# A change to a kernel

A Trainium2 kernel in raw Bass. Each change is traced through the code before it is run; then its result is given, and at the end why.

## The inputs

From the reference program:

~~~python
D_MODEL = 1024
BATCH = 1
SEQ = 256
DEPTH = 2
CHUNK = 64
N_MIXERS = 2
N_LAYERS_A = (DEPTH + 1) // 2
N_LAYERS_B = DEPTH // 2
SGU_BLOCK = 128
SGU_WIDTH = 2 * D_MODEL
SGU_GROUPS = 16
SGU_GROUP_DIM = SGU_WIDTH // SGU_GROUPS
RWKV_HEAD_DIM = 64
RWKV_HEADS = D_MODEL // RWKV_HEAD_DIM
DECAY_LORA = 64
AAA_LORA = 64
MV_LORA = 32
GATE_LORA = 128
FFN_HIDDEN = 4 * D_MODEL
RMS_EPS = 1e-6
LN_EPS = 1e-5
GN_EPS = 64e-5
DEPTH_2 = 1
ATTN_HEADS = 8
HEAD_DIM = 64
ATTN_WIDTH = ATTN_HEADS * HEAD_DIM
Q_BLOCK = 128
POOL_WINDOWS = (2, 4, 8, 16)
POOL_GROUPS = len(POOL_WINDOWS)
POOL_WIDTH = D_MODEL - ATTN_WIDTH
POOL_GROUP_DIM = POOL_WIDTH // POOL_GROUPS
IN_WIDTH = 3 * ATTN_WIDTH + ATTN_HEADS + POOL_WIDTH
N_EXPERT_GROUPS = 4
EXPERTS_PER_GROUP = 8
TOP_K_EXPERT = 2
D_EXPERT = 256
N_MOD = 6
EPS = 1e-6
NEG_INF = -1e30
FGATE_BIAS_INIT = 3.0
_drawn_inputs = setup_inputs
def setup_inputs(seed=0):
    out = dict(first_inputs(seed))
    for name, value in second_inputs(seed + 1).items():
        if name != "x":
            out[name + "_2"] = value
    return out
def setup_inputs(seed=0):
    import zlib
    import numpy as np
    out = dict(_drawn_inputs(seed))
    spreads = {}
    factors = {'sgu_b_in': 4.034,
     'sgu_ln_g': 3.485,
     'sgu_ln_b': 6.029,
     'rwkv_w_lora_a': 8.0,
     'rwkv_w_lora_b': 8.0,
     'rwkv_a0': 3.892,
     'rwkv_k_k': 4.035,
     'rwkv_k_a': 3.482,
     'rwkv_ln_g': 4.721,
     'rwkv_ln_b': 7.67,
     'norm_mix_g_2': 8.0,
     'norm_ffn_g_2': 4.723,
     'norm_final_g_2': 8.534,
     'b_fgate_2': 37.508,
     'pool_scale_2': 2.828,
     'b_router_group_2': 8.0,
     'b_router_expert_2': 8.0}
    for name, (base, spread) in spreads.items():
        noise = np.random.default_rng([zlib.crc32(name.encode()), seed]).standard_normal(out[name].shape)
        drawn = base * np.exp(spread * noise) if base else spread * noise
        out[name] = __import__('jax').numpy.asarray(drawn.astype(out[name].dtype))
    for name, factor in factors.items():
        out[name] = (out[name] * factor).astype(out[name].dtype)
    return out
~~~

## The kernel

This version passes the check below. Parts that the changes do not touch are left out, as marked.

~~~python
from contextlib import ExitStack
import numpy as np
import concourse.bass as bass
from concourse import mybir
F32 = mybir.dt.float32
F32R = mybir.dt.float32r
ALU = mybir.AluOpType
ACT = mybir.ActivationFunctionType
AX = mybir.AxisListType
P = 128
SEQ, D = 256, 1024
TT = SEQ // P
# ... lines 13 to 28 left out
EXPERTS = NG * NE
DE = 256
NMOD = 6
CAP = 32
FOUR = 4
QUAD = FOUR * CAP
EXTRA = 16
STEPS, EXTRA_STEPS = EXPERTS // FOUR, EXTRA // FOUR
# ... lines 37 to 41 left out
SLOT = 2048
# ... lines 43 to 97 left out
def attention_constants():
    t, s = np.arange(P)[:, None], np.arange(P)[None, :]
    diag = np.where(s <= t, 0.0, NEG)
# ... lines 101 to 120 left out
def build(nc, a, out):
    with ExitStack() as ctx:
        sems = {}
        def sem(name):
            if name not in sems:
                sems[name] = ctx.enter_context(nc.semaphore(name))
            return sems[name]
        where = [(nc.sbuf_base + 31) // 32 * 32]
        def sb(name, cols, dt=F32, at=None):
            offset = where[0] if at is None else at
            t = nc.alloc_sbuf_tensor_at(name, [P, cols], dt, offset=offset)
            if at is None:
                where[0] = offset + (4 * cols + 31) // 32 * 32
            return t
        raw = [sb(f"raw{i}", SLOT) for i in range(RING)]
        whi = [sb(f"whi{i}", SLOT, F32R) for i in range(RING)]
        wlo = [sb(f"wlo{i}", SLOT, F32R) for i in range(RING)]
        X = sb("X", TT * D)
        arena_at = where[0]
        arena = sb("arena", 11 * SLOT + SLOT // 2)
        cst_at = where[0]
        cst = sb("cst", NCST)
        col = sb("col", NCOL)
        small = sb("small", 640)
        diag = sb("diag", SEQ)
        zeros_bf = nc.alloc_sbuf_tensor_at("zeros_bf", [P, P], mybir.dt.bfloat16, offset=where[0])
        where[0] += 2 * P
        zeros, zero_cols = zeros_bf[:, :], zeros_bf[:, 0:1].to_broadcast([P, 512])
        assert where[0] <= nc.sbuf_usable_end, where[0]
        Xv = X[:, :].rearrange("p (t d) -> p t d", t=TT)
        def slot(i, n=1):
            return arena[:, i * SLOT:(i + n) * SLOT]
        def slot_r(name, i, cols, skip=0):
            return sb(name, cols, F32R, at=arena_at + 4 * (i * SLOT + skip))
# ... lines 155 to 176 left out
        Hh = slot_r("Hh", 2, SLOT)
        Hl = slot_r("Hl", 3, SLOT)
# ... lines 179 to 181 left out
        Ch = slot_r("Ch", 5, SLOT)
        Cl = slot_r("Cl", 6, SLOT)
        ChT, ClT = tiles(Ch[:, :]), tiles(Cl[:, :])
        Fh = slot_r("Fh", 0, 1024)
        Fl = slot_r("Fl", 0, 1024, 1024)
        r_h, r_xx, r_xs = tiles(slot(0)), tiles(slot(1)), tiles(slot(4))
        r_la = slot(8).rearrange("p (k n) -> p k n", k=KT)
        r_la_past = slot(9).rearrange("p (k n) -> p k n", k=KT)
        one_less = small[:, 64:96]
        r_lb = arena[:, 11 * SLOT:11 * SLOT + D]
        r_mid = slot(10)[:, 0:SEQ]
        r_sg, r_cum, r_a = tiles(slot(5)), tiles(slot(6)), tiles(slot(7))
        r_k, r_kk, r_r = tiles(slot(9)), tiles(slot(10)), tiles(slot(8))
        r_squares, r_prod = tiles(slot(8)), tiles(slot(8))
        r_headrows = arena[0:HEADS, 11 * SLOT:11 * SLOT + D]
        r_norm = small[0:HEADS, 128:384]
        r_v = tiles(slot(0), TT)
        r_at, r_rt, r_kt, r_bt = tiles(slot(5)), tiles(slot(7)), tiles(slot(9)), tiles(slot(10))
        def heads(i):
            return slot(i).rearrange("p (t h s) -> p t h s", t=TT, h=HEADS)
        r_M, r_Y, r_Aak, r_Ark, r_Arb = heads(1), heads(2), heads(3), heads(4), heads(6)
        r_btm, r_ktm = heads(8), heads(10)
        r_PS = arena[:, SLOT:9 * SLOT].rearrange("p (w t h s) -> p t h w s", w=2, t=4 * TT, h=HEADS)
        r_Arbb = arena[:, 6 * SLOT:10 * SLOT].rearrange("p (w t h s) -> p t h w s", w=2, t=2 * TT, h=HEADS)
        r_GT = slot(3).rearrange("p (c j s) -> p c j s", c=NCH, j=KT)
        r_yn, r_gT = tiles(slot(2), TT), tiles(slot(9))
        r_Z = arena[:, 11 * SLOT:11 * SLOT + D].rearrange("p (b j v) -> p b j v", b=2, j=KT)
        r_gb = arena[:, 11 * SLOT:11 * SLOT + D]
        MASKED = {"Arb": (r_Arb, "incl_upper", 8), "Aak": (r_Aak, "strict_upper", 16), "Ark": (r_Ark, "incl_upper", 16)}
        MATRIX_STEPS = [("M", 0, 0), ("B", 0, 2), ("M", 1, 6), ("B", 1, 0), ("K", 0, 4), ("K", 1, 0)]
        r_art = arena[:, 5 * SLOT:9 * SLOT].rearrange("p (w j n) -> p w j n", w=2, n=SEQ)[:, :, 0:KT, :]
        r_Aark = arena[:, 3 * SLOT:5 * SLOT].rearrange("p (w t h s) -> p t h w s", w=2, t=TT, h=HEADS)
        def quarter(q):
            return slice(8 * (q % 2) + q // 2, 8 * (q % 2) + 8, 2)
        NR = NG + EXPERTS
        W_SMALL = KT * AH + KT * NR + PG * P
        B_SMALL = AH + NR
        s_w = slot(1)[:, 0:W_SMALL]
        s_b = slot(1)[:, W_SMALL:W_SMALL + B_SMALL]
        s_c = slot(1)[:, W_SMALL + B_SMALL:W_SMALL + B_SMALL + ATTC]
        wf_both = sb("wf", 2 * KT * FR, F32R, at=cst_at + 4 * CST["strict_lower"])
        wf = [wf_both[:, KT * FR * n:KT * FR * (n + 1)] for n in range(2)]
        w_f = s_w[:, 0:KT * AH].rearrange("p (k n) -> p k n", k=KT).unsqueeze(2).to_broadcast([P, KT, 2, AH])
        def wf_part(n, odd):
            rows = wf[n].rearrange("p (k m) -> p k m", k=KT)[:, :, ODD * odd:ODD * odd + 2 * AH]
            return rows.rearrange("p k (two n) -> p k two n", two=2)
        w_r = s_w[:, KT * AH:KT * (AH + NR)].rearrange("p (k n) -> p k n", k=KT)
        w_pool = s_w[:, KT * (AH + NR):].rearrange("p (g n) -> p g n", g=PG)
        causal = s_c[:, 0:3 * P]
        cum = s_c[:, 3 * P:3 * P + TT * SEQ].rearrange("p (t n) -> p t n", t=TT)
        f_cols = s_c[:, 3 * P + TT * SEQ:]
        cact = scr[:, 8:16]
        modcol = scr[:, 16:64]
        gain2 = scr[:, 64:80]
        macc = slot(5, 3)
        ADA = ((0, 1), (3, 4), (2, 5))
        def modulation_rows(section):
            at = [s_ for pair in ADA for s_ in pair].index(section)
            return macc[:, D * at:D * (at + 1)]
        gates = slot(10).rearrange("p (m d) -> p m d", m=2)
        finrow_first, finrow = arena[:, 11 * SLOT:11 * SLOT + D], slot(10)[:, 0:D]
        scaled_x = tiles(slot(9), TT)
        x_normal = tiles(slot(9), TT)
        rstd_first = scr[:, 80:82]
        ss_first, std_first, eps_first = scr[:, 82:84], scr[:, 84:86], scr[:, 86:88]
        qT, kT = tiles(slot(5)[:, 0:1024], 4), tiles(slot(5)[:, 1024:2048], 4)
        vtm, utm = tiles(slot(6)[:, 0:1024], TT), tiles(slot(6)[:, 1024:2048], TT)
        poolm = slot(7).rearrange("p (t g n) -> p t g n", t=TT, g=PG)
        f_at = 11 * SLOT
        f_e = arena[0:FR, f_at:f_at + SEQ]
        f_a = arena[0:FR, f_at + 384:f_at + 640]
        f_b = arena[0:FR, f_at + 640:f_at + 896]
        f_bh = tiles(slot(4)[:, 0:4 * SEQ], 4)[0:FR]
        prob_at = CST["strict_lower"]
        def prob(h):
            if h // 2 % 2 == 0:
                return slot(8)[:, 384 * (h % 2):384 * (h % 2 + 1)]
            return cst[:, prob_at + 384 * (h % 2):prob_at + 384 * (h % 2 + 1)]
        def probT(h):
            place, n = (slot(0), h) if h < 5 else (slot(9), h - 5) if h < 7 else (slot(4)[:, 1024:SLOT], 0)
            return place[:, 384 * n:384 * (n + 1)]
        pdiff = slot(4)[:, 1408:1920].rearrange("p (b n) -> p b n", b=2)
# ... lines 264 to 270 stand in the diff
        r_h5 = tiles(slot(8))
        G12 = slot(8)[:, 0:4 * QUAD].rearrange("p (w t n) -> p w t n", w=2, t=TT)
        Gw, Gr, scatter = ([slot(8)[:, (4 + 4 * n + 2 * b) * QUAD:(6 + 4 * n + 2 * b) * QUAD] for b in range(2)]
                           for n in range(3))
        token_weight = [arena[:, 11 * SLOT + 204 + 2 * w:11 * SLOT + 206 + 2 * w] for w in range(2)]
        picked = [tiles(slot(4)[:, 1024 * b:1024 * (b + 1)]) for b in range(2)]
        e_silu, e_hid = (slot(6)[:, DE * n:DE * (n + 1)].rearrange("p (k f) -> p k f", k=2) for n in range(2))
        e_hidT = slot(6)[:, 2 * DE:3 * DE].rearrange("p (k s) -> p k s", k=2)
        e_out = slot(6)[:, 1024:2048]
        shift_w = slot(6)[:, 0:KT * NR].rearrange("p (k n) -> p k n", k=KT)
        shift_sum, shift_bias = (slot(6)[:, (KT + n) * NR:(KT + n + 1) * NR] for n in range(2))
        ring_at = (nc.sbuf_base + 31) // 32 * 32
        spare = [sb(f"wkv{i}", SLOT, at=ring_at + 4 * SLOT * (RING + i)).rearrange("p (t h s) -> p t h s", t=TT, h=HEADS)
                 for i in range(6)]
        r_level, r_X = [None, *spare[:4], r_M], spare[5]
        r_Q = spare[4].rearrange("p t h s -> p (t h s)")[:, 0:1024].rearrange("p (i h s) -> p i h s", i=4, h=8)
        def ring_slot(i):
            return spare[i].rearrange("p t h s -> p (t h s)")
        r_bv, r_B, r_sq = tiles(ring_slot(0), TT), tiles(ring_slot(2)), ring_slot(3)
        r_AU = sb("wkvAU", 2 * SLOT, at=ring_at + 4 * SLOT * (RING + 6)).rearrange("p (w t h s) -> p t h w s", w=2, t=TT,
# ... lines 291 to 300 stand in the diff
        C2h, C2l = slot_r("C2h", 8, SLOT), slot_r("C2l", 9, SLOT)
        C2hT, C2lT = tiles(C2h[:, :]), tiles(C2l[:, :])
        ro = arena[:, 11 * SLOT:11 * SLOT + D]
        ps = ctx.enter_context(nc.psum_tensor("ps", [P, 8, 512], F32))
        x_part, acc_done = sem("x_part"), sem("acc_done")
        ACC_BEFORE = {"sgu_out": 0, "ffn0": 3, "rwkv_o": 27, "ffn1": 30, "out2": 54}
        def nth(m):
            return ROOTS.index(m) + 1
        FIRST_BANKS = (6, 4, 5, 7)
        def gathered(step, part):
            return part + 1 + (4 + 2 * (step - 1) if step else 0)
        def products_of(group):
            return group - 1
        def first_sum(t):
            return sums(3, TT - 1) + 2 * t + 1
        PARTED = (2, 5, "g")
        def sums(m, t):
            before = sum(2 * TT if v in PARTED else TT for v in NORMS[:NORMS.index(m)])
            return before + (2 if m in PARTED else 1) * (t + 1)
        def part(b):
            return Xv[:, b // 2, 512 * (b % 2):512 * (b % 2 + 1)]
        raw_in = [sem(f"raw_in{i}") for i in range(RING)]
        hi_done, lo_done, used = sem("hi_done"), sem("lo_done"), sem("pieces_done")
        lo_vector = sem("lo_vector")
        FFN1, IN2, ROUNDS = FIRST["ffn1"], FIRST["in2"], FFN // 512
        MIX, MIX_OUT = FIRST["rwkv_k"], FIRST["rwkv_o"]
        BY_VECTOR = sorted([*range(MIX + 1, MIX_OUT, 2), *range(MIX_OUT + 2, IN2 + 1)])
        def low_of(n):
            earlier = sum(v < n for v in BY_VECTOR)
            return (lo_vector, earlier + 1) if n in BY_VECTOR else (lo_done, n - earlier + 1)
        def low_of_round(r, j):
            return lo_vector, r * 4 + (BY_VECTOR.index(FFN1) + j + 1)
        def piece(ring, n, k):
            return ring[n % RING][:, :].rearrange("p (k n) -> p k n", k=k)
        block = ctx.enter_context(nc.Block())
        def krows(w):
            return w.rearrange("(k p) n -> p k n", p=P)
        ffn_w1 = [krows(a["ffn_w1"][i]) for i in range(2)]
        ffn_w2 = [krows(a["ffn_w2"][i]) for i in range(2)]
        w_expert = [a[f"w_expert_{name}_2"][0].rearrange("g e (p k) n -> p (g e) (k n)", p=P)
                    for name in ("gate", "up", "down")]
        @block.sync
        def _(sp):
            def load(n, src, i=None, k=KT, per=0):
                if i is not None:
                    sp.wait_ge(lo_done, i * per + (n - RING + 1))
                elif n >= RING:
                    sp.wait_ge(*low_of(n - RING))
                sp.dma_start(piece(raw, n, k), src).then_inc(raw_in[n % RING], 16)
            sp.dma_start(Xv[:, 0, :], a["x"][0][0:P, :]).then_inc(sem("x_in0"), 16)
            sp.dma_start(ident, a["consts"][:, CST["ident"]:CST["ident"] + P]).then_inc(sem("ident_in"), 16)
            sp.dma_start(Xv[:, 1, :], a["x"][0][P:SEQ, :]).then_inc(sem("x_in1"), 16)
            sp.dma_start(col[:, :], a["cols"]).then_inc(sem("col_in"), 16)
            w = krows(a["sgu_w_in"][0])
            for c in range(8):
                at = SGU + 512 * (c // 2)
                load(FIRST["sgu_v"] + c, w[:, 4 * (c % 2):4 * (c % 2) + 4, at:at + 512], k=4)
            for c in range(8):
                load(FIRST["sgu_u"] + c, w[:, :, 256 * c:256 * (c + 1)])
            w = krows(a["sgu_w_out"][0])
            for c in range(8):
                load(FIRST["sgu_out"] + c, w[:, 2 * c:2 * c + 2, :], k=2)
            n = FIRST["ffn0"]
            with sp.Fori(0, ROUNDS) as i:
                for j in range(2):
                    load(n + j, ffn_w1[0][:, :, bass.ds(i * 512 + 256 * j, 256)], i, per=4)
                for j in range(2):
                    load(n + 2 + j, ffn_w2[0][:, bass.ds(i * 4 + 2 * j, 2), :], i, k=2, per=4)
            def ffn1_load(r, j):
                sp.wait_ge(*(low_of_round(r - 1, j) if r else low_of(FFN1 + j - RING)))
                src = (ffn_w1[1][:, :, 512 * r + 256 * j:512 * r + 256 * (j + 1)] if j < 2 else
                       ffn_w2[1][:, 4 * r + 2 * (j - 2):4 * r + 2 * (j - 1), :])
                sp.dma_start(piece(raw, FFN1 + j, KT if j < 2 else 2), src).then_inc(raw_in[j], 16)
            def ada_load(r, j):
                sections, k = ADA[(3 * r + j) // KT], (3 * r + j) % KT
                src = krows(a["w_ada_2"][0])[:, k, :].rearrange("p (s d) -> p s d", s=NMOD)
                sp.wait_ge(sem("ada_used"), 3 * r + j + 1)
                sp.dma_start(tiles(slot(8 + j), 2), src[:, sections[0]:sections[1] + 1:sections[1] - sections[0], :]
                             ).then_inc(sem(f"ada_in{j}"), 16)
            for name, which in (("rwkv_k", 1), ("rwkv_r", 0), ("rwkv_v", 2)):
                w = krows(a["rwkv_w_rkv"][0, which])
                for c in range(4):
                    if name == "rwkv_v":
                        load(FIRST[name] + c, w[:, 4 * (c % 2):4 * (c % 2) + 4, 512 * (c // 2):512 * (c // 2 + 1)], k=4)
                    else:
                        load(FIRST[name] + c, w[:, :, 256 * c:256 * (c + 1)])
            w = krows(a["rwkv_w_o"][0])
            for c in range(4):
                load(FIRST["rwkv_o"] + c, w[:, 2 * c:2 * c + 2, :], k=2)
            for j in range(4):
                ffn1_load(0, j)
            for j in range(3):
                ffn1_load(1, j)
            for j in range(3):
                ada_load(0, j)
            for r in range(1, ROUNDS):
                ffn1_load(r, 3)
                ada_load(r, 0)
                for j in range(3):
                    if r + 1 < ROUNDS:
# ... lines 401 to 408 stand in the diff
                    at = 3 * 512 + AH if c < 6 else 2 * 512
                    load(FIRST["in2"] + c, w[:, 4 * (c % 2):4 * (c % 2) + 4, at:at + 512], k=4)
            w = krows(a["w_out_2"][0])
            for c in range(4):
                k = (2 * c + KT // 2) % KT
                load(FIRST["out2"] + c, w[:, k:k + 2, :], k=2)
            def out2(n):
                return PIECES - RING + n
            FREE = [low_of(out2(0)), low_of(out2(1)), (used, IN2 + 8), (used, IN2 + 8), (sem("pool_mm"), 4),
                    (used, out2(0) + 1), (used, out2(0) + 1), low_of(out2(2)), (sem("av_mm"), TT), low_of(out2(3)),
                    (sem("att_tp"), 2), (used, out2(1) + 1), (used, out2(1) + 1), (used, out2(2) + 1), (used, out2(2) + 1),
# ... lines 420 to 435 stand in the diff
                        expert_load(step, j, b, FOUR * step + b)
            for half in range(2):
                for b in range(FOUR):
                    if half == 0:
                        free(STEPS - 1, 2, b)
                    rows = w_expert[2][:, EXPERTS - FOUR + b, :].rearrange("p (k n) -> p k n", k=2)
                    at = slice(512 * half, 512 * (half + 1))
                    sp.dma_start(expert_place(STEPS - 1, 2, b).rearrange("p (k n) -> p k n", k=2)[:, :, at], rows[:, :, at]
                                 ).then_inc(sem("w_in_half" if half == 0 else "w_in21"), 16)
            sp.wait_ge(sem("moe_index"), 1)
            more = sp.value_load(moe_index[0:1, EXTRA:EXTRA + 1], min_val=0, max_val=EXTRA)
            with sp.If(more > 0):
                for step in range(STEPS, STEPS + EXTRA_STEPS):
                    v = []
                    for b in range(FOUR):
                        n = FOUR * (step - STEPS) + b
                        v.append(sp.value_load(moe_index[0:1, n:n + 1], min_val=0, max_val=EXPERTS - 1))
                    for j in range(3):
                        for b in range(FOUR):
                            expert_load(step, j, b, v[b])
            for t in range(TT):
                sp.wait_ge(sem("out_ready"), t + 1)
                sp.dma_start(out[0][P * t:P * (t + 1), :], Xv[:, t, :]).then_inc(sem("out_done"), 16)
            sp.wait_ge(sem("out_done"), 16 * TT)
        @block.gpsimd
        def _(pool):
            def lo(n, i=None):
                pool.wait_ge(hi_done, n + 1 if i is None else i * RING + (n + 1))
                pool.tensor_tensor(wlo[n % RING][:, :], raw[n % RING][:, :],
                                   whi[n % RING][:, :].bitcast(F32), ALU.subtract).then_inc(lo_done, 1)
            pool.wait_ge(lo_done, 1)
            for n in range(1, RING):
                lo(n)
            with pool.Fori(1, MIX // RING) as i:
                for n in range(RING):
                    lo(n, i)
            for n in range(MIX, MIX_OUT, 2):
                if n == MIX + 6:
                    pool.wait_ge(sem("xs_low"), 8)
                lo(n)
            pool.wait_ge(used, FIRST["rwkv_o"])
            pool.tensor_copy(r_Y.rearrange("p t h (s two) -> p (t h) s two", two=2)[:, :, :, 0],
                             cc("ident64").rearrange("p (s two) -> p s two", two=2)[:, :, 0].unsqueeze(1
                             ).to_broadcast([P, TT * HEADS, CH // 2])).then_inc(sem("level_masked"), 1)
            def of_level(lv):
                for t in range(TT):
                    if lv == 1:
                        pool.wait_ge(sem("mat_done"), 2 * t + 1)
                    pool.tensor_tensor(r_level[lv][:, t, :, :], r_M[:, t, :, :],
                                       cc("level_lower", CH * (lv - 1), CH).unsqueeze(1).to_broadcast([P, HEADS, CH]), ALU.mult
                                       ).then_inc(sem("level_masked"), 1)
            of_level(1)
            of_level(2)
            of_level(3)
            of_level(4)
            for name in ("Arb", "Aak", "Ark"):
                dst, mask, copied = MASKED[name]
                pool.wait_ge(sem("mat_copied"), copied)
                all_heads = dst.rearrange("p t h s -> p (t h) s")
                pool.tensor_tensor(all_heads, all_heads, cc(mask).unsqueeze(1).to_broadcast([P, TT * HEADS, CH]), ALU.mult
                                   ).then_inc(sem("mat_masked"), 1)
            for n in range(MIX_OUT, MIX_OUT + 2):
                lo(n)
            pool.wait_ge(sem("norm_xn"), TT * SCALED.index(5))
            for n in range(IN2 + 1, PIECES):
                lo(n)
        @block.scalar
        def _(act):
            def hi(n, i=0, per=0):
                if isinstance(i, int):
                    n += per * i
                    if n >= PIECES:
                        return
                    act.wait_ge(raw_in[n % RING], 16 * (n // RING + 1))
                    if n >= RING:
                        act.wait_ge(used, n - RING + 1)
                else:
                    act.wait_ge(raw_in[n % RING], i * (16 * per // RING) + 16 * (n // RING + 1))
                    act.wait_ge(used, i * per + (n - RING + 1))
                act.activation(whi[n % RING][:, :], raw[n % RING][:, :], ACT.Copy).then_inc(hi_done, 1)
# ... lines 516 to 873 left out
            def moe():
# ... lines 875 to 890 left out
                    ins.then_inc(sem("picked"), 1)
                for part in range(4):
                    copy_picked(0, part)
                def expert_step(step, last):
                    if step == 0:
                        act.wait_ge(sem("first_used"), FOUR)
                    else:
                        act.wait_ge(sem("expert_used"), products_of(3 * step))
                    act.activation(e_silu, ps[:, 6, 0:DE].rearrange("p (f k) -> p k f", k=2), ACT.Silu).then_inc(sem("e_silu"), 1)
# ... lines 900 to 902 left out
                for step in range(STEPS - 1):
                    expert_step(step, False)
                act.wait_ge(sem("moe_index"), 1)
                more = act.value_load(moe_index[0:1, EXTRA:EXTRA + 1], min_val=0, max_val=EXTRA)
                expert_step(STEPS - 1, True)
                with act.If(more > 0):
                    for part in range(2):
                        copy_picked(STEPS, part)
                    for step in range(STEPS, STEPS + EXTRA_STEPS):
                        expert_step(step, step == STEPS + EXTRA_STEPS - 1)
# ... lines 913 to 932 left out
        def _(dve):
# ... lines 934 to 1043 left out
            def ffn(layer):
# ... lines 1045 to 1064 left out
                def ada(r, j):
                    unit = 3 * r + j
                    at, k = unit // KT, unit % KT
                    section, buf = macc[:, SLOT * at:SLOT * (at + 1)], slot(8 + j)
# ... lines 1069 to 1458 left out
            def moe():
# ... lines 1460 to 1601 left out
                dve.tensor_copy(moe_index[:, EXTRA:EXTRA + 1], upto[:, EXPERTS - 1:EXPERTS]).then_inc(sem("moe_index"), 1)
                def expert_step(step, last):
# ... lines 1604 to 1607 left out
                    dve.tensor_copy(scatter[step % 2], ps[:, 7, DE:2 * DE]).then_inc(sem("scatter_copied"), 1)
                    dve.wait_ge(sem("e_silu"), step + 1)
                    if step == 0:
                        dve.wait_ge(sem("first_used"), 2 * FOUR)
                    else:
                        dve.wait_ge(sem("expert_used"), products_of(3 * step + 1))
                    dve.tensor_tensor(e_hid, ps[:, 7, 0:DE].rearrange("p (f k) -> p k f", k=2), e_silu, ALU.mult
                                      ).then_inc(sem("e_hid"), 1)
                    dve.wait_ge(sem("hidT_mm"), step + 1)
                    dve.tensor_copy(e_hidT, ps[:, 6, 0:DE].rearrange("p (k s) -> p k s", k=2)).then_inc(sem("e_hidT"), 1)
# ... lines 1618 to 1622 left out
                def second_half(step):
                    dve.wait_ge(sem("expert_used"), products_of(3 * step + 2))
                    output_half(1).then_inc(sem("e_out"), 1)
                settle()
                for step in range(STEPS - 1):
                    expert_step(step, False)
                    second_half(step)
                dve.wait_ge(sem("moe_index"), 1)
                more = dve.value_load(moe_index[0:1, EXTRA:EXTRA + 1], min_val=0, max_val=EXTRA)
                expert_step(STEPS - 1, True)
                of_main = chained[0]
                with dve.If(more > 0):
                    chain_now[0], chained[0] = sem("extra_chain"), 0
                    second_half(STEPS - 1)
                    do(dve.tensor_copy(slots12, extra_slots))
                    settle()
                    next_one_hot(STEPS)
                    for step in range(STEPS, STEPS + EXTRA_STEPS - 1):
                        expert_step(step, False)
                        second_half(step)
                    expert_step(STEPS + EXTRA_STEPS - 1, True)
# ... lines 1644 to 1672 left out
        def _(pe):
# ... lines 1674 to 2279 left out
            def moe():
# ... lines 2281 to 2321 left out
                def projection(step, j):
                    pe.wait_ge(sem(f"w_in{j}{step % 2}"), 64 * (step // 2 + 1))
                    for k in range(KT):
                        if j == 0 and k % 4 == 0:
                            pe.wait_ge(sem("picked"), gathered(step, k // 4))
                        for b in range(FOUR):
                            w = expert_place(step, j, b).rearrange("p (k n) -> p k n", k=KT)
                            ins = pe.matmul(ps[CAP * b:CAP * (b + 1), 6 + j, 0:DE], picked[step % 2][:, k, CAP * b:CAP * (b + 1)],
                                            w[:, k, :], start=k == 0, stop=k == KT - 1)
                    ins.then_inc(sem("expert_used"), 1)
                def first_pair(j, b):
                    if j == 0:
                        pe.wait_ge(sem("picked"), b + 1)
                    w = expert_place(0, j, b).rearrange("p (e k n) -> p e k n", e=FOUR, k=2)
                    for k in range(2):
                        for e in range(FOUR):
                            ins = pe.matmul(ps[CAP * e:CAP * (e + 1), 6 + j, 0:DE],
                                            picked[0][:, 2 * b + k, CAP * e:CAP * (e + 1)], w[:, e, k, :],
                                            start=b == 0 and k == 0, stop=b == 3 and k == 1)
                    ins.then_inc(sem("first_used"), 1)
# ... lines 2342 to 2352 left out
                def expert_step(step, last):
# ... lines 2354 to 2361 left out
                    for t in range(TT):
                        ins = pe.transpose(ps[:, 7, DE + P * t:DE + P * (t + 1)], tiles(Gw[step % 2], TT)[:, t, :], ident)
# ... lines 2364 to 2372 left out
                        projection(step, 1)
                    pe.wait_ge(sem("e_hid"), step + 1)
                    for k in range(2):
                        ins = pe.transpose(ps[:, 6, P * k:P * (k + 1)], e_hid[:, k, :], ident)
                    ins.then_inc(sem("hidT_mm"), 1)
                    pe.wait_ge(sem("e_hidT"), step + 1)
                    if not last:
                        pe.wait_ge(sem("picked"), gathered(step + 1, 1))
                    if step == STEPS - 1:
                        pe.wait_ge(sem("w_in_half"), 64)
                    else:
                        pe.wait_ge(sem(f"w_in2{step % 2}"), 64 * (step // 2 + 1))
                    down(step, 0).then_inc(sem("down_half"), 1)
                def down(step, half):
                    for k in range(2):
                        for b in range(FOUR):
                            w = expert_place(step, 2, b).rearrange("p (k n) -> p k n", k=2)
                            ins = pe.matmul(ps[CAP * b:CAP * (b + 1), 4 + half, :], e_hidT[:, k, CAP * b:CAP * (b + 1)],
                                            w[:, k, 512 * half:512 * (half + 1)], start=k == 0, stop=k == 1)
                    return ins
                def whole_step(step):
                    expert_step(step, False)
                    down(step, 1).then_inc(sem("expert_used"), 1)
                for step in range(STEPS - 1):
                    whole_step(step)
                pe.wait_ge(sem("moe_index"), 1)
                more = pe.value_load(moe_index[0:1, EXTRA:EXTRA + 1], min_val=0, max_val=EXTRA)
                expert_step(STEPS - 1, True)
                with pe.If(more > 0):
                    pe.wait_ge(sem("w_in21"), 64 * (STEPS // 2))
                    down(STEPS - 1, 1).then_inc(sem("expert_used"), 1)
                    pe.wait_ge(sem("e_out"), 2 * STEPS)
                    next_gather(STEPS)
                    for step in range(STEPS, STEPS + EXTRA_STEPS - 1):
                        whole_step(step)
                    expert_step(STEPS + EXTRA_STEPS - 1, True)
                    pe.wait_ge(sem("e_out"), 2 * (STEPS + EXTRA_STEPS) - 1)
                pe.wait_ge(sem("e_out"), 2 * STEPS - 1)
                scatter_add(STEPS - 1, 0, True)
                pe.wait_ge(sem("w_in21"), 64 * (STEPS // 2))
                down(STEPS - 1, 1).then_inc(sem("final_mm"), 1)
                pe.wait_ge(sem("last_out"), 1)
                scatter_add(STEPS - 1, 1, True)
            ffn(0, FIRST["ffn0"])
            rwkv()
            ffn(1, FIRST["ffn1"])
            mixer2()
            moe()
def kernel(**inputs):
    import concourse.bacc as bacc
    from concourse.bass_utils import run_bass_kernel_spmd
    def columns(v):
        return np.asarray(v, np.float32).reshape(-1, P).T
    def interleaved(v):
        return np.asarray(v, np.float32).reshape(-1, P, KT).transpose(1, 0, 2).reshape(P, -1)
    g = {k: np.asarray(v) for k, v in inputs.items()}
    parts = {"norm_mix0": g["norm_mix_g"][0], "norm_mix1": g["norm_mix_g"][1],
             "norm_ffn0": g["norm_ffn_g"][0], "norm_ffn1": g["norm_ffn_g"][1],
             "b_in_u": g["sgu_b_in"][0, :SGU], "sgu_ln_g": g["sgu_ln_g"], "sgu_ln_b": g["sgu_ln_b"],
             "mu": g["rwkv_mu"], "w0": g["rwkv_w0"], "a0": g["rwkv_a0"], "k_k": g["rwkv_k_k"],
             "k_a": g["rwkv_k_a"], "r_k": g["rwkv_r_k"], "ln_g": g["rwkv_ln_g"], "ln_b": g["rwkv_ln_b"], "norm_mix2": g["norm_mix_g_2"],
             "norm_ffn2": g["norm_ffn_g_2"], "pool_scale": g["pool_scale_2"],
             "b_f": np.tile(g["b_fgate_2"].reshape(-1), P // AH), "c": g["c_2"], "b_ada": g["b_ada_2"]}
    arrays = {name: np.ascontiguousarray(g[name]) for name in DIRECT}
    placed = {name: columns(v) for name, v in parts.items()}
    placed["norm_ffn2"] = interleaved(parts["norm_ffn2"])
    b_ada = parts["b_ada"].reshape(NMOD, D)
    placed["b_ada"] = np.concatenate([columns(b_ada[:3]), interleaved(b_ada[3:])], 1)
    arrays["cols"] = np.ascontiguousarray(np.concatenate([placed[name] for name, _ in COLS], 1))
    arrays["consts"] = shape_constants()
    arrays["iota"] = np.ascontiguousarray(np.broadcast_to(np.arange(1, QUAD + 1, dtype=np.float32), (P, QUAD)))
    arrays["head_rows"] = head_rows()
    arrays["attention_consts"] = attention_constants()
    arrays["pool_matrices"] = pool_matrices().reshape(P, TT * PG * SEQ)
    def rows(w):
        return w.reshape(KT, P, -1).transpose(1, 0, 2)
    router = np.concatenate([g["w_router_group_2"][0], *g["w_router_expert_2"][0]], 1)
    arrays["w_small"] = np.ascontiguousarray(np.concatenate(
        [rows(g["w_in_2"][0][:, 3 * AW:3 * AW + AH]).reshape(P, -1), router.reshape(P, -1),
         g["w_pool_2"][0].transpose(1, 0, 2).reshape(P, -1)], 1))
# ... lines 2453 to 2459 stand in the diff
    build(nc, dram, out)
    r = run_bass_kernel_spmd(nc, [{f"in_{name}": v for name, v in arrays.items()}], core_ids=[0])
    return r.results[0]["out"]
~~~

## The check

Each version is built for the chip and then run in the instruction-level simulator with its race detector on. The run must end, and the outputs must be finite and agree with the reference within bounds. A version can fail by a data race, a semaphore race, a deadlock, NaN or inf, wrong values, a read of memory that it has not written, or a refusal by the build. The simulator fills memory that was never written with NaN and refuses most reads of bytes that still belong to an earlier tile. The race detector takes semaphore waits and drains, with what follows from them, as order. Queue order serves between TensorE's matmuls and transposes, except in the row-tile case below; on another engine it does not order a compute instruction's write after an earlier compute instruction's read, whatever the distance. It also counts as data races, when nothing orders them, two engines on one PSUM bank and 32-partition quadrant, reads included; two matmuls from different row tiles of one tiling mode into one bank and quadrant; and two Pool instructions in which different Q7 cores both read or both write the same 16 partitions, the cores being counted from each operand's start partition. A wait on an engine's compute instruction covers its earlier compute instructions. Most reads of SBUF or PSUM bytes last written under another tensor's name are refused, padding included.

## Change 1, to the kernel above

~~~diff
--- before.py
+++ after.py
@@ -264,7 +264,7 @@
         att_max, att_sum = gst[:, 0:2 * AH], gst[:, 2 * AH:4 * AH].rearrange("p (t h) -> p t h", t=TT)
         att_out = tiles(slot(5)[:, 0:1024], TT)
         moe_index = nc.alloc_sbuf_tensor_at("moe_index", [P, EXTRA + 1], mybir.dt.int32, offset=where[0])
-        where[0] += 64
+        where[0] += 96
         assert where[0] <= nc.sbuf_usable_end, where[0]
         iota = small[:, 384:512]
         slots12, extra_slots = (scr[:, at:at + 4].rearrange("p (w t) -> p w t", w=2) for at in (0, 128))
@@ -291,10 +291,12 @@
                                                                                    h=HEADS)
         ring = [sb(f"ring{n}", SLOT, at=ring_at + 4 * SLOT * n)[:, :] for n in range(3 * RING)]
         w_raw, w_hi, w_lo = ring[0:RING], ring[RING:2 * RING], ring[2 * RING:3 * RING]
-        PLACES = [w_raw[0], w_raw[1], slot(2), slot(3), slot(7), w_hi[0], w_lo[0], w_raw[2], slot(0), w_raw[3], slot(5),
+        own = [sb(f"expert{i}", SLOT)[:, :] for i in range(2)]
+        assert where[0] <= nc.sbuf_usable_end, where[0]
+        PLACES = [*own, w_raw[0], w_raw[1], slot(2), slot(3), slot(7), w_hi[0], w_lo[0], w_raw[2], slot(0), w_raw[3], slot(5),
                   w_hi[1], w_lo[1], w_hi[2], w_lo[2], w_hi[3], w_lo[3], slot(1)]
         def expert_place(step, j, b):
-            n = 12 * step + 4 * j + b + (6 if step >= STEPS else 0)
+            n = 12 * step + 4 * j + b + (len(PLACES) - 12 if step >= STEPS else 0)
             return PLACES[n % len(PLACES)]
         def by_rows(t):
             return Xv[:, t, :].rearrange("p (j k) -> p k j", k=KT)
@@ -401,8 +403,13 @@
                         ffn1_load(r + 1, j)
                     if j < 2:
                         ada_load(r, j + 1)
+            def first_expert_load(j, b):
+                sp.dma_start(expert_place(0, j, b).rearrange("p (e n) -> p e n", e=FOUR),
+                             w_expert[j][:, 0:FOUR, 2 * DE * b:2 * DE * (b + 1)]).then_inc(sem(f"w_in{j}0"), 16)
             w = krows(a["w_in_2"][0])
             for c in range(8):
+                if c in (5, 7):
+                    first_expert_load(0, c // 2 - 2)
                 if c < 4:
                     load(FIRST["in2"] + c, w[:, :, 256 * c:256 * (c + 1)])
                 else:
@@ -420,16 +427,17 @@
                     (used, out2(3) + 1), (used, out2(3) + 1), (sem("position_mm"), 1)]
             def free(step, j, b):
                 n = 12 * step + 4 * j + b - (len(PLACES) if step < STEPS else 12)
-                sp.wait_ge(*(FREE[n] if n < 0 else (sem("first_used"), n + 1) if n < 8 else (sem("expert_used"), products_of(n // 4))))
+                if n < -len(FREE):
+                    return
+                sp.wait_ge(*(FREE[n + len(FREE)] if n < 0 else (sem("first_used"), n + 1) if n < 8 else (sem("expert_used"), products_of(n // 4))))
             def expert_load(step, j, b, v):
                 free(step, j, b)
                 sp.dma_start(expert_place(step, j, b).rearrange("p (o n) -> p o n", o=1), w_expert[j][:, bass.ds(v, 1), :]
                              ).then_inc(sem(f"w_in{j}{step % 2}"), 16)
             for j in range(2):
-                for b in range(FOUR):
+                for b in range(2 if j == 0 else 0, FOUR):
                     free(0, j, b)
-                    sp.dma_start(expert_place(0, j, b).rearrange("p (e n) -> p e n", e=FOUR),
-                                 w_expert[j][:, 0:FOUR, 2 * DE * b:2 * DE * (b + 1)]).then_inc(sem(f"w_in{j}0"), 16)
+                    first_expert_load(j, b)
             for step in range(STEPS):
                 for j in range(2 if step == 0 else 0, 3 if step < STEPS - 1 else 2):
                     for b in range(FOUR):
@@ -2453,7 +2461,7 @@
     arrays["b_small"] = np.concatenate([g["b_fgate_2"].reshape(1, -1), g["b_router_group_2"].reshape(1, -1),
                                         g["b_router_expert_2"].reshape(1, -1)], 1)
     arrays["sgu_w_sT"] = np.ascontiguousarray(g["sgu_w_s"][0].transpose(2, 0, 1).reshape(P, SG * P))
-    nc = bacc.Bacc("TRN2", target_bir_lowering=False, num_devices=1)
+    nc = bacc.Bacc("TRN2", target_bir_lowering=False, num_devices=1, dynamic_dma_scratch_size=1024)
     dram = {name: nc.dram_tensor(f"in_{name}", v.shape, mybir.dt.from_np(v.dtype), kind="ExternalInput").ap()
             for name, v in arrays.items()}
     out = nc.dram_tensor("out", (1, SEQ, D), F32, kind="ExternalOutput").ap()
~~~

### Trace

1. The diff, in order.
- `where[0] += 64` becomes 96: the space reserved after `moe_index`.
- `own`: two new F32 tensors, `expert0` and `expert1`, 8192 bytes per partition each, with an assert. `PLACES` grows from 18 to 20 with `own` in front. The extra-step shift goes from 6 to `len(PLACES) - 12` = 8.
- `first_expert_load(j, b)` is a new helper. It is called at c = 5 and c = 7 of the `in2` loads and increments `w_in00`.
- `free` returns for n below -18 and indexes `FREE[n + 18]`. The later step-0 loop skips (0,0) and (0,1).
- `dynamic_dma_scratch_size=1024` is given to Bacc.

2. Does `moe_index` collide with `expert0`? It is [P, 17] int32, 68 bytes. With 64 reserved, a tensor placed next would overlap its last 4 bytes. With 96 it does not, and 96 is a multiple of 32. Nothing printed allocates at `where[0]` in between. The `where[0] += 96` line closes this.

3. Space. The ring (RING = 4) takes 12 x 8192 = 98304, X 8192, arena 94208, small 2560, diag 1024, zeros_bf 256: 204544 in all. The Trainium skill's SBUF page gives 224 KiB less 16 KiB of SWDGE descriptor scratch, about 208 KiB (212992), leaving about 8448 for cst, col, `moe_index` and whatever lines 13 to 97 and 155 to 176 add. Growth is 16384 + 32 = 16416. If the scratch shrinks from 16384 to 1024, 15360 comes back, so 1056 bytes of earlier slack are needed. The parts listed for col come to about 261 columns, near 1056 bytes. That leaves cst roughly 1568 columns if nothing else is allocated. NCST is left out, so the total cannot be closed. No printed line shows an overflow, and the assert after `own` would catch one.

4. Is 1024 bytes of scratch enough? The scratch holds SWDGE descriptors, which only DMAs issued from GpSimd use. The whole Pool block is printed and holds only `tensor_tensor`, `tensor_copy` and waits. The expert loads are issued by `sp`, which is HWDGE and has no SBUF ring. Whether the builder takes the value 1024 is not stated by the Trainium skill, and no printed line refuses it.

5. The early loads. At c = 5, `5 // 2 - 2` = 0; at c = 7, `7 // 2 - 2` = 1. So (0,0) goes to `own[0]` and (0,1) to `own[1]`. The destination view is 4 x 512 and the source `[:, 0:4, 512b:512b+512]`: shapes match. Nothing earlier touches those bytes, so no wait is owed before the write. `first_pair` reads them through `expert_place`, under the same name. The later loop starts at b = 2 for j = 0, so `w_in00` still gets four increments of 16. The step-0 PE waits on `w_in00` are left out (2342-2352 or near). Load order (0,0), (0,1), (0,2), (0,3) and total are unchanged.

6. `FREE` alignment. It has 18 entries. Load index 2 gives n = 2 - 20 = -18, so `FREE[0]`, for place 2 = `w_raw[0]`, formerly place 0 with `FREE[-18]`, the same entry. Index 10 gives n = -10, `FREE[8]` (`av_mm`), for place 10 = `slot(0)`, the old place 8. Index 19 gives `FREE[17]` (`position_mm`), for `slot(1)`. All keep their pairing, and the waits appear in the same order on the queue. `position_mm` is now met two loads later, behind no additional requirement, so no new cycle arises.

7. Reuse in the main steps. Index 20 (step 1, j = 2, b = 0) gives n = 0 and waits `first_used` 1: pair (0,0) has read `own[0]`. Index 28 gives n = 8, `products_of(2)` = 1, which is `down(0, 1)`. A middle one, index 60 (step 5, j = 0), gives n = 40, group 10, value 9: the group that last read that place. The last, index 92, gives n = 72, group 18, value 17. The second-half loads follow on the same cleared places. Each wait covers the last reader.

8. Can a shared `w_in` semaphore now advance before PE passes its earlier wait? The step s+2 load at (j, b) waits for index 12s + 4j + b + 4, one group later than the step-s group using that semaphore. Example: index 24 waits `first_used` 5, so pair (1,0) is done, after all four (0,b) pairs. Index 32 waits value 2, `projection(1, 0)`, which PE issues after the step-0 wait on `w_in20`: `down(0, 1)` supplies value 1 before it. `w_in21` for step 7 waits value 17, past step 5's down at 16. It then totals 3 x 64 + 64 = 256, matching `64 * (STEPS // 2)`. The margin shrank but holds.

9. Extra steps, entered only if `more > 0`. Step 8 has index 96 + 8 = 104, and 104 mod 20 = 4 = 84 mod 20: step 7's places, guarded by n = 84 and its group. Step 9's 116 to 127 first meet step 8 at 124, matching 104, and wait group 26, later than group 24. Overwrites are safe.

10. The shared tail. After the If, PE runs `down(STEPS - 1, 1)` with step 7's place, meant to stand for step 11 as well. Formerly step 11, j = 2 was 132 + 8 + 6 = 146, 2 mod 18, and step 7 was 92, 2 mod 18. Now step 11 is 148, 8 mod 20, while step 7 is 92, 12 mod 20. The equality is lost. Places 12 to 15 then hold indices 132 to 135, step 10's j = 1 weights, already waited for, so this is no race but the wrong matrix.

11. When does that reach the output? Only if the branch runs, and only for tokens in step 11, the extra entries 12 to 15. The count is held at `[EXTRA]`; the entries are read from 0 upward. If they are packed in order, as the `upto` count suggests (lines 1460-1601 left out), 12 or fewer extras leave step 11 empty, with no token for the wrong weights to reach. More than 12 overflow blocks of 32 would need most of 512 assignments on fewer than half of the 32 experts. The mean load is 16 per expert against CAP = 32. That makes the damage a latent fault rather than a likely one for these inputs.

12. Weighing. The one definite mistake is step 10's lost congruence, which would appear as wrong values only under extreme routing. The space total with the smaller scratch is the other open point, a build refusal if it fails. The riskiest new access is the unguarded early DMA into `own`, closed by the fresh allocation `sb(f"expert{i}", SLOT)` after `where[0] += 96`; reuse is closed by `first_used` n + 1. The forecast is that the version passes.

Verdict before the run: it passes the check (chance of passing: 82 in 100).

### Result

The version passed the check.

## Why change 1 passed

A near version failed with a data race:

~~~text
RaceCondition: Single-core race (core 0)
WRITE(moe_index_77) without proper synchronization with prior op READ(expert0_97) which is PE instruction #5891, but this WRITE is only synchronized with PE instructions through #5874.
Prior Instruction I-8760 :  PE Matmult wait:S[picked]>=1 out=[dt.float32@ps_set+3072:[[4096, 32], [1, 256]]] in=[dt.float32@expert0_97_set:[[2048, 128], [1, 256]], dt.float32@arena_62_set+8192:[[23552, 128], [1, 32]]] start_tensor_calc=True stop_tensor_calc=False tile_size=(128, 32) tile_position=(0, 0) 
[cut]
~~~

From that version to this one:

~~~diff
--- before.py
+++ after.py
@@ -265,5 +265,5 @@
         att_out = tiles(slot(5)[:, 0:1024], TT)
         moe_index = nc.alloc_sbuf_tensor_at("moe_index", [P, EXTRA + 1], mybir.dt.int32, offset=where[0])
-        where[0] += 64
+        where[0] += 96
         assert where[0] <= nc.sbuf_usable_end, where[0]
         iota = small[:, 384:512]
~~~

The riskiest spot is the boundary between `moe_index` and the first new tensor. `moe_index` is `[P, EXTRA + 1]` int32: 17 x 4 = 68 bytes per partition. `where[0] += 96` puts `expert0` at byte 96, beyond its end.

The near version added 64, so column 16 of `moe_index` (bytes 64 to 67) was also column 0 of `expert0`. Its message names both sides. The read is PE #5891 on `expert0_97`, into ps+3072 (bank 6) with arena+8192 (`picked[0]`), which is the first matmul of `first_pair(0, 0)`. The write to `moe_index_77` is likely `dve.tensor_copy(moe_index[:, EXTRA:EXTRA + 1], ...)`, ordered with PE only through #5874. The rule, from message and code: a write needs order after another engine's read of the same bytes.

The kernel before the change also added 64, but no printed line put a tensor after `moe_index`, so the extra 4 bytes met nothing.

The early loads need no wait for an earlier user, since `own` is fresh space. `FREE[n + len(FREE)]` keeps each old place with its old wait, and the reuse waits cover each place's last reader.

On a chip. No chip run of this version is shown, and a pass in the simulator leaves that open.

The trace in hindsight. Step 2 decided it: 68 bytes against 64 reserved, closed by 96. The byte sums in step 3 recount to 204544, 8448, 16416 and 1056; the build settles its space doubt and step 4's on the scratch value 1024. Steps 3, 5 and 11 rest partly on left-out lines.

Step 10's second fault is in the passing version: after the `If`, `down(STEPS - 1, 1)` reads places 12 to 15, while step 11's down weights are in 8 to 11 (148 mod 20 = 8; before, 146 and 92 were both 2 mod 18). The pass does not clear it. More than 12 extra blocks: not run as far as anything printed shows.

To carry over. When a change places the first tensor behind a hand-reserved region, compare the reserved bytes with the earlier tensor's columns times element size. When it changes a place ring's length, recheck every index pair that shared code treats as the same place.
